# A change to a kernel

A Trainium2 kernel in raw Bass. Each change is traced through the code before it is run; then its result is given, and at the end why.

## The inputs

From the reference program:

~~~python
D_MODEL = 1024
BATCH = 1
SEQ = 512
DEPTH = 2
DEC_BATCH = 1
DEC_SEQ = 64
PAST_LEN = 256
CHUNK = 64
WINDOW = 128
WIN_CHUNKS = WINDOW // CHUNK
HEAD_DIM = 64
N_Q_HEADS = 8
N_KV_HEADS = 2
Q_PER_KV = N_Q_HEADS // N_KV_HEADS
ATT_WIDTH = N_Q_HEADS * HEAD_DIM
KV_WIDTH = N_KV_HEADS * HEAD_DIM
ROPE_THETA = 10000.0
GM_GROUPS = 4
GM_CH = 128
GM_WIDTH = GM_GROUPS * GM_CH
GM_CHUNK = 128
D_MIX = ATT_WIDTH + GM_WIDTH
D_IN = ATT_WIDTH + 2 * KV_WIDTH + 2 * GM_WIDTH
N_EXPERTS = 16
N_EXPERT_GROUPS = 4
EXPERTS_PER_GROUP = N_EXPERTS // N_EXPERT_GROUPS
TOP_K = 2
D_EXPERT = 512
ALPHA = (2 * DEPTH) ** 0.25
BETA = (8 * DEPTH) ** -0.25
LN_EPS = 1e-5
NEG_INF = -1e30
kernel_name = "hymba_swa_sink_gmlp_grouped_moe_stream_step"
_drawn_inputs = setup_inputs
def setup_inputs(seed: int = 0) -> dict:
    key = jax.random.key(seed)
    ks = jax.random.split(key, 24)
    f32 = jnp.float32
    n = lambda k, s: jax.random.normal(k, s, f32)
    cache_len = min(WINDOW, PAST_LEN)
    col_scale = jnp.concatenate([
        jnp.ones((ATT_WIDTH + KV_WIDTH,), f32), jnp.full((KV_WIDTH,), BETA, f32),
        jnp.full((GM_WIDTH,), BETA, f32), jnp.ones((GM_WIDTH,), f32)])
    return {
        "x_prompt": n(ks[0], (BATCH, SEQ, D_MODEL)),
        "x_sample": n(ks[1], (DEC_BATCH, DEC_SEQ, D_MODEL)),
        "cache_k": n(ks[2], (DEPTH, DEC_BATCH, cache_len, N_KV_HEADS, HEAD_DIM)),
        "cache_v": n(ks[3], (DEPTH, DEC_BATCH, cache_len, N_KV_HEADS, HEAD_DIM)),
        "w_in": n(ks[4], (DEPTH, D_MODEL, D_IN)) * (D_MODEL ** -0.5) * col_scale,
        "sinks": 0.5 * n(ks[5], (DEPTH, N_Q_HEADS)),
        "gm_ln_g": 1.0 + 0.02 * n(ks[6], (DEPTH, GM_GROUPS, GM_CH)),
        "gm_ln_b": 0.02 * n(ks[7], (DEPTH, GM_GROUPS, GM_CH)),
        "gm_ws": n(ks[8], (DEPTH, GM_GROUPS, GM_CHUNK, GM_CHUNK)) * (0.5 * GM_CHUNK ** -0.5),
        "gm_bs": 1.0 + 0.1 * n(ks[9], (DEPTH, GM_GROUPS, GM_CHUNK)),
        "out_norm_a": 1.0 + 0.02 * n(ks[10], (DEPTH, ATT_WIDTH)),
        "out_norm_b": 1.0 + 0.02 * n(ks[11], (DEPTH, GM_WIDTH)),
        "w_o": n(ks[12], (DEPTH, D_MIX, D_MODEL)) * (D_MIX ** -0.5) * BETA,
        "ln1_g": 1.0 + 0.02 * n(ks[13], (DEPTH, D_MODEL)),
        "ln1_b": 0.02 * n(ks[14], (DEPTH, D_MODEL)),
        "w_router": n(ks[15], (D_MODEL, N_EXPERTS)) * (D_MODEL ** -0.5),
        "router_bias": 0.01 * n(ks[16], (N_EXPERTS,)),
        "w_gate": n(ks[17], (DEPTH, N_EXPERTS, D_MODEL, D_EXPERT)) * (D_MODEL ** -0.5),
        "w_up": n(ks[18], (DEPTH, N_EXPERTS, D_MODEL, D_EXPERT)) * (D_MODEL ** -0.5) * BETA,
        "w_down": n(ks[19], (DEPTH, N_EXPERTS, D_EXPERT, D_MODEL)) * (D_EXPERT ** -0.5) * BETA,
        "ln2_g": 1.0 + 0.02 * n(ks[20], (DEPTH, D_MODEL)),
        "ln2_b": 0.02 * n(ks[21], (DEPTH, D_MODEL)),
    }
def setup_inputs(seed=0):
    import zlib
    import numpy as np
    out = dict(_drawn_inputs(seed))
    spreads = {}
    factors = {'sinks': 8.0, 'gm_ln_g': 7.362, 'gm_ln_b': 7.668, 'out_norm_a': 5.17, 'out_norm_b': 11.878}
    for name, (base, spread) in spreads.items():
        noise = np.random.default_rng([zlib.crc32(name.encode()), seed]).standard_normal(out[name].shape)
        drawn = base * np.exp(spread * noise) if base else spread * noise
        out[name] = __import__('jax').numpy.asarray(drawn.astype(out[name].dtype))
    for name, factor in factors.items():
        out[name] = (out[name] * factor).astype(out[name].dtype)
    return out
~~~

## The kernel

This version passes the check below. Parts that the changes do not touch are left out, as marked.

~~~python
from contextlib import ExitStack
import numpy as np
import concourse.bass as bass
from concourse import mybir
F32 = mybir.dt.float32
F32R = mybir.dt.float32r
I32 = mybir.dt.int32
BF16 = mybir.dt.bfloat16
U32 = mybir.dt.uint32
ALU = mybir.AluOpType
ACT = mybir.ActivationFunctionType
AX = mybir.AxisListType.X
P = 128
D = 1024
KT_N = D // P
SEQ, DEC, PAST = 512, 64, 256
DEPTH = 2
NT = 5
ROWS = NT * P
HALF = 512
NE = 16
NG = 4
# ... lines 23 to 28 left out
BIG = 1e30
SCALE = 64 ** -0.5
OOB = 1 << 20
UNITS_PROJ = 8
UNITS_WO = 4
EXPERT_UNITS = 6
# ... lines 35 to 41 stand in the diff
SO_MOE = UNITS_PROJ + UNITS_WO
SO_BODY = SO_MOE + 4
SO_LAST = SO_BODY + BODIES * BODY_UNITS
OVB = NE * (BLOCKS - 1)
def fill_plan():
    count = dict.fromkeys("ABCDEFGH", 0)
    at = {}
    def fill(name, bank):
        at[name] = (bank, count[bank], 0)
        count[bank] += 1
    for t in range(NT):
        for h in range(2):
            fill(("xt", t, h), "EF"[h])
# ... lines 55 to 93 left out
        at[name] = (bank, count[bank], 2)
        count[bank] += NE
    return at, count
def build(nc, x_prompt, x_sample, cache_k, cache_v, w_in, sinks, gm_ln_g, gm_ln_b, gm_ws, gm_bs,
# ... lines 98 to 102 left out
    with ctx:
        def sb(name, shape, dt=F32):
            return ctx.enter_context(nc.sbuf_tensor(name, shape, dt))
        def sem(name):
            return ctx.enter_context(nc.semaphore(name))
        def over(base, name, shape, dt=F32, at=0):
            return nc.alloc_sbuf_tensor_at(name, shape, dt, offset=base + at)
# ... lines 110 to 113 left out
        base_t = nc.sbuf_base
        arena_t = sb("arena_t", [P, 2 * KT_N * ROWS])
        base_m = nc.sbuf_base
        arena_m = sb("arena_m", [P, NT * (3 * HALF + 256)])
        table = sb("table", [P, 4, HALF])
        rope = sb("rope", [P, NT, 2, 64])
        ident = sb("ident", [P, P])[:, :]
        small = sb("small", [P, 416])
# ... lines 122 to 126 left out
        xt_lo = over(base_t, "xt_lo", [P, KT_N, ROWS], F32R, 4 * KT_N * ROWS)
        keys_hi = over(base_t, "keys_hi", [P, 7 * P], F32R)
        keys_lo = over(base_t, "keys_lo", [P, 7 * P], F32R, at=3584)
        q_hi = over(base_t, "q_hi", [P, 4, P], F32R, at=7168)
        q_lo = over(base_t, "q_lo", [P, 4, P], F32R, at=9216)
        probs = over(base_t, "probs", [P, 2, 4, 2, 256], at=11264)
        probs_t = over(base_t, "probs_t", [P, 2, 4, P], at=27648)
        mask = over(base_t, "mask", [P, 3, 256], at=31744)
        ws_t = over(base_t, "ws_t", [P, 4, P], at=34816)
        consts = over(base_t, "consts", [P, 3 * P + 46 + 8 * NT])
        x1_t = over(base_t, "x1_t", [P, KT_N, P], at=36864)
        h_hi = over(base_t, "h_hi", [P, 4, 2 * P], F32R)
        h_lo = over(base_t, "h_lo", [P, 4, 2 * P], F32R, at=4096)
        raw_far = over(base_t, "raw_far", [P, RX - RB, 4, HALF], at=8192)
        xe_hi = over(base_t, "xe_hi", [P, KT_N, 2 * P], F32R, at=24576)
        xe_lo = over(base_t, "xe_lo", [P, KT_N, 2 * P], F32R, at=32768)
        before_b = over(base_t, "before_b", [P, P], BF16, at=3584)
        ones_b = over(base_t, "ones_b", [P, P], BF16, at=3840)
        iota_far = over(base_t, "iota_far", [P, P], at=4096)
        pick = over(base_t, "pick", [P, (NT + 1) * NE], BF16, at=4608)
        QB = 4 * NT * HALF
        q = over(base_m, "q", [P, NT, HALF])
        u = over(base_m, "u", [P, NT, HALF], at=QB)
        gv = over(base_m, "gv", [P, NT, HALF], at=2 * QB)
        kv = over(base_m, "kv", [P, NT, 256], at=3 * QB)
        rope_a = over(base_m, "rope_a", [P, HALF], at=QB + 3 * 4 * HALF)
        rope_b = over(base_m, "rope_b", [P, HALF], at=QB + 4 * 4 * HALF)
        mt_hi = over(base_m, "mt_hi", [P, KT_N, P], F32R, at=2 * QB)
        mt_lo = over(base_m, "mt_lo", [P, KT_N, P], F32R, at=2 * QB + 4 * D)
        squares = over(base_m, "squares", [P, HALF], at=2 * QB + 8 * D)
        ln1_shift = over(base_m, "ln1_shift", [P, 2, NT * HALF])[:, :, 0:HALF]
        rows = over(base_m, "rows", [P, 2, D])
# ... lines 159 to 165 stand in the diff
        desc4, valid, invalid = consts[:, c0 + 32:c0 + 36], consts[:, c0 + 36:c0 + 41], consts[:, c0 + 41:c0 + 46]
        parts_f = consts[:, c0 + 46:c0 + 46 + 8 * NT]
        at = [0]
        def sm(*shape):
            n = int(np.prod(shape))
            at[0] += n
# ... lines 172 to 175 left out
        sink, bs, rbias, eps = sm(8), sm(4), sm(NE), sm(1)
# ... lines 177 to 179 left out
        mv, sd, rs = sm(NT, 2), sm(NT), sm(NT)
        sq, rms, rn = sm(NT, 2), sm(NT, 2), sm(NT, 2)
        w12, warm = sm(NT, 2), sm(6)
# ... lines 183 to 190 left out
        sums, col_sums = spare[:, 256:256 + 2 * NE], spare[:, 288:288 + 2 * NE]
        raw_logits, neg_mean = spare[:, 320:320 + NT * NE], spare[:, 400:400 + NT]
        offset, spread_cols = spare[:, 408:408 + NE], spare[:, 424:424 + 4 * NE]
        def rcols(k, n, name):
            return over(base_m, name, [P, n], at=3 * QB + 320 * k)
        score, sel, in_group, sel2, pick1, pick2, rcol = (
            rcols(k, NT * NE, n) for k, n in enumerate(("score", "sel", "in_group", "sel2", "pick1", "pick2", "rcol")))
        group8, best1, group_left, best8, best2, left16 = (
            over(base_m, f"last_{k}", [P, 16], at=3 * QB + 4224 + 64 * k)[:, 0:n] for k, n in enumerate((8, 8, 8, 8, 8, 16)))
        work = over(base_m, "work_wide", [P, 6 * NT * NG], at=3 * QB + 4608)
# ... lines 201 to 203 left out
        first_idx = over(base_m, "first_idx", [P, ON_CHIP], at=2 * QB + 8 * D + 160)
        ranked = over(base_m, "ranked", [P, NT, ON_CHIP], at=2 * QB + 8 * D + 192)
        in_slot = over(base_m, "in_slot", [P, ON_CHIP, NT, P], BF16, at=QB + 4 * HALF)
# ... lines 207 to 212 left out
        x1_dram = nc.dram_tensor("x1_rows", [ROWS, D], F32, kind="Internal").ap()
        y2_dram = nc.dram_tensor("y2_rows", [2 * ROWS, D], F32, kind="Internal").ap()
        slot_dram = nc.dram_tensor("slot_rows", [NSLOT, 2], I32, kind="Internal").ap()
        bank = {b: ctx.enter_context(nc.psum_tensor("bank" + b, [P, HALF], F32)) for b in "ABCDEFGH"}
        filled = {b: sem("filled" + b) for b in "ABCDEFGH"}
        freed = {b: sem("freed" + b) for b in "ABCDEFGH"}
        raw_in = [sem(f"raw_in{i}") for i in range(RX)]
        hi_done = sem("hi_done")
        lo_done = sem("lo_done")
        half_used = sem("half_used")
        x0_in, x1_in, x_in, boot = sem("x0_in"), sem("x1_in"), sem("x_in"), sem("boot")
        go = sem("go")
        held_pool, held_act, held_dve, held_pe, held_sp = (sem("held_" + n) for n in ("pool", "act", "dve", "pe", "sp"))
        x_ready = sem("x_ready")
        layer_in = sem("layer_in")
        ws_in, mask_in, consts_in = sem("ws_in"), sem("mask_in"), sem("consts_in")
        hi_x, hi_m, hi_e, hi_h = sem("hi_x"), sem("hi_m"), sem("hi_e"), sem("hi_h")
        q_done, k_done = sem("q_done"), sem("k_done")
        vn_done = sem("vn_done")
        hi_k, hi_q, tril_done = sem("hi_k"), sem("hi_q"), sem("tril_done")
        top_done, exp_done = sem("top_done"), sem("exp_done")
        norm_done = sem("norm_done")
        kv_out = sem("kv_out")
# ... lines 236 to 242 stand in the diff
        tables_done, w12_done = sem("tables_done"), sem("w12_done")
        score_done, pick_done, slot_done = sem("score_done"), sem("pick_done"), sem("slot_done")
        slots_init, slots_out, idx_in = sem("slots_init"), sem("slots_out"), sem("idx_in")
        in_slot_done, rows_zero = sem("in_slot_done"), sem("rows_zero")
        cur_done = sem("cur_done")
# ... lines 248 to 255 stand in the diff
        block = ctx.enter_context(nc.Block())
        HALVES = UNITS // 2
        def nth(name, l, i=0, c=0):
            b, base, stride = FILL[name]
            return l * NFILL[b] + (i * stride if stride else 0) + (base + c + 1)
        def wait_filled(eng, name, l, i=0, c=0):
            eng.wait_ge(filled[FILL[name][0]], nth(name, l, i, c))
        def wait_free(eng, name, l, i=0, c=0):
            eng.wait_ge(freed[FILL[name][0]], nth(name, l, i, c))
        def wait_read(eng, name, l, i=0, c=0):
            eng.wait_ge(freed[FILL[name][0]], nth(name, l, i, c) + 1)
        def bank_of(name):
            return bank[FILL[name][0]]
        def done(ins, name):
# ... lines 270 to 277 stand in the diff
            return 256 if s in (2, 3) else HALF
        def place(s):
            return s % RB if s < SO_MOE else (s - SO_MOE) % RX
        def raw_unit(s):
            m = place(s)
            return raw[:, m, :, :] if m < RB else raw_far[:, m - RB, :, :]
        def raw_count(l, s, i=0):
            small_units, big_units = SO_MOE // RB, NE * EXPERT_UNITS // RX
            if s < SO_MOE:
                return 16 * (l * (small_units + big_units) + s // RB + 1)
            nth_there = (s - SO_MOE) // RX + 1 + i * (BODY_UNITS // RX)
            if place(s) < RB:
                return 16 * (l * (small_units + big_units) + small_units + nth_there)
            return 16 * (l * big_units + nth_there)
        def wait_place(sp, l, s, i=0):
            back = RB if RB <= s < SO_MOE + RB else RX
            sp.wait_ge(lo_done, unit_no(l, s, i) + 1 + RX - back)
        def wait_half(act, l, s, i=0):
            act.wait_ge(half_used, l * HALVES + i * (BODY_UNITS // 2) + (s // 2 + 1))
        def wait_slot(act, l, s):
            if s < RB:
                return
            old = s - RB
# ... lines 301 to 304 left out
        def split_hi(act, l, s, i=0, after=None, c=0):
            act.wait_ge(raw_in[place(s)], raw_count(l, s, i))
            if after == "half":
                wait_half(act, l, s - RB, i)
            elif after is not None:
# ... lines 310 to 313 left out
            act.activation(w_hi[:, s % RB, :, 0:n], raw_unit(s)[:, :, 0:n], ACT.Copy).then_inc(hi_done, 1)
        def split_lo(dve, l, s, i=0):
            dve.wait_ge(hi_done, unit_no(l, s, i) + 1)
            n = width(s)
            dve.tensor_tensor(w_lo[:, s % RB, :, 0:n], raw_unit(s)[:, :, 0:n],
                              w_hi[:, s % RB, :, 0:n].bitcast(F32), ALU.subtract).then_inc(lo_done, 1)
        def wait_unit(pe, l, s, i=0):
            pe.wait_ge(lo_done, unit_no(l, s, i) + 1 + RX)
        def hi_out(act, name, l, dst, s, i=0, c=0):
            wait_filled(act, name, l, i, c)
            act.activation(dst, bank_of(name)[:, :].rearrange("p (k n) -> p k n", k=4), ACT.Copy).then_inc(s, 1)
        def lo_out(dve, name, l, lo, hi, s, value, i=0):
            dve.wait_ge(s, value)
            read(dve.tensor_tensor(lo, bank_of(name)[:, :].rearrange("p (k n) -> p k n", k=4), hi.bitcast(F32),
                                   ALU.subtract), name)
# ... lines 329 to 339 stand in the diff
                        body(e, b, ran0 + e * (BLOCKS - 1) + b - 1)
# ... lines 341 to 346 stand in the diff
            return past
        @block.sync
        def _(sp):
            def issue(s, dst, src):
                sp.dma_start(dst, src).then_inc(raw_in[place(s)], 16)
            def load(l, s, src, i=0, n=HALF):
# ... lines 353 to 355 left out
                if s == RB:
# ... lines 357 to 362 left out
            def gate_up(l, s, e, i=0):
                for w in (w_gate, w_up):
                    for k in range(2):
                        load_expert(l, s, w[l, e, k * HALF:(k + 1) * HALF, :].rearrange("(t p) n -> p t n", t=4), i)
# ... lines 367 to 372 left out
            past = new_past(sp)
            with sp.Fori(0, DEPTH) as l:
                s = 0
                for c0, n in ((1280, HALF), (HALF, 256), (0, HALF), (768, HALF)):
                    for k in range(2):
                        load(l, s, w_in[l, k * HALF:(k + 1) * HALF, c0:c0 + n], n=n)
# ... lines 379 to 393 left out
                def block_units(e, b, ran):
                    srcs = [w[l, e, k * HALF:(k + 1) * HALF, :] for w in (w_gate, w_up) for k in range(2)]
                    srcs += [w_down[l, e, :, c * HALF:(c + 1) * HALF] for c in range(2)]
                    for n, src in enumerate(srcs):
                        sp.wait_ge(ov_dve, ran * DVE_STEPS + (1, 4, 5, 6, 7, 10)[n])
                        sp.dma_start(raw[:, n % RB, :, :], src.rearrange("(t p) n -> p t n", p=P)).then_inc(ov_unit, 16)
                def units_used(ran):
                    sp.wait_ge(ov_unit, ran * (16 * 6))
                    sp.sem_inc(held_sp, 1)
                    sp.wait_ge(ov_dve, ran * DVE_STEPS)
                    sp.sem_inc(held_sp, 1)
                overflow(sp, l, past, block_units, held_sp, units_used)
            for t in range(NT):
# ... lines 407 to 409 left out
                else:
                    sp.dma_start(y_sample[0], x[0:DEC, 4, :]).then_inc(stores, 16)
            sp.wait_ge(stores, 16 * NT)
        @block.gpsimd
        def _(pool):
            def hold(s, v):
                pool.wait_ge(s, v)
                pool.sem_inc(held_pool, 1)
            pool.memset(eps, EPS).then_inc(go, 1)
            hold(go, 1)
            pool.memset(x[DEC:P, 4, :], 0.0).then_inc(go, 1)
# ... lines 421 to 433 left out
            past = new_past(pool)
            with pool.Fori(0, DEPTH) as l:
# ... lines 436 to 459 left out
                pool.dma_start(gmv_sample[l, 0], gv[0:DEC, 4, :]).then_inc(kv_out, 16)
                pool.dma_start(table[:, 0:2, :], ln1_g[l].rearrange("(a c) -> a c", a=2).partition_broadcast(P)).then_inc(ln1_g_in, 16)
                hold(filled["F"], nth(("mt", 0, 1), l))
                pool.dma_start(ln1_shift, ln1_b[l].rearrange("(a c) -> a c", a=2).partition_broadcast(P)).then_inc(ln1_b_in, 16)
                for t in range(NT):
                    hold(x1_ready, NT * l + t + 1)
                    pool.dma_start(x1_dram[t * P:(t + 1) * P, :], x[:, t, :]).then_inc(x1_out, 16)
                    if t == 0:
# ... lines 468 to 474 left out
                        pool.tensor_scalar(iota_far[:, :], iota, -float(OOB), None, ALU.add).then_inc(tables_done, 1)
                pool.dma_start(table[:, 0:2, :], ln2_g[l].rearrange("(a c) -> a c", a=2).partition_broadcast(P)).then_inc(table2_in, 16)
                pool.dma_start(table[:, 2:4, :], ln2_b[l].rearrange("(a c) -> a c", a=2).partition_broadcast(P)).then_inc(table2_in, 16)
                hold(rows_zero, l + 1)
# ... lines 479 to 483 left out
                def scatter(e):
                    pool.indirect_dma_start(
                        out=y2_dram, out_offset=bass.IndirectOffsetOnAxis(ap=idx[:, e, 0:1].bitcast(U32), axis=0),
                        in_=expert_out[:, e % 2, :], in_offset=None,
                        bounds_check=2 * ROWS - 1, oob_is_err=False).then_inc(out_sent[e % 2], 16)
                hold(x1_out, 16 * NT * (l + 1))
                for e in range(2):
                    hold(cur_done, 3 * l + e + 1)
                    gather(e, cur_src[:, e:e + 1])
                hold(cur_done, 3 * l + 3)
                for e in range(2, ON_CHIP):
                    hold(filled["F"], nth(("xe", 1), l, 0, e - 2))
                    gather(e, cur_src[:, e:e + 1])
                hold(slots_init, 16 * l + 16)
                hold(slot_done, l + 1)
# ... lines 499 to 502 left out
                        .then_inc(slots_out, 16)
                hold(slots_out, 16 * 2 * NT * (l + 1))
                pool.dma_start(idx[:, :, :], slot_dram.rearrange("(e s) o -> s e o", e=NE)[0:P, :, :],
                               allow_slow_non_contiguous=True).then_inc(idx_in, 16)
                hold(idx_in, 16 * l + 16)
# ... lines 508 to 521 stand in the diff
                    pool.indirect_dma_start(
                        out=rows[:, 0, :], out_offset=None, in_=x1_dram,
                        in_offset=bass.IndirectOffsetOnAxis(ap=ov_src[:, 0:1].bitcast(U32), axis=0),
                        bounds_check=ROWS - 1, oob_is_err=False).then_inc(ov_rows, 16)
                    hold(ov_act, ran * ACT_STEPS + 11)
                    hold(ov_dve, ran * DVE_STEPS + 12)
                    pool.indirect_dma_start(
                        out=y2_dram, out_offset=bass.IndirectOffsetOnAxis(ap=ov_pair[:, 0:1].bitcast(U32), axis=0),
# ... lines 530 to 536 stand in the diff
            act.wait_ge(go, 1)
            past = new_past(act)
            def rows_hi_x(l, t):
                for h in range(2):
                    hi_out(act, ("xt", t, h), l, t_cols(xt_hi, h, t), hi_x)
            for t in range(NT):
                rows_hi_x(0, t)
                if t == 0:
                    split_hi(act, 0, 0)
                    act.wait_ge(raw_in[1], 16)
                    act.sem_inc(held_act, 1)
                    act.dma_start(x[:, 1, :], x_prompt[0, P:2 * P, :]).then_inc(x1_in, 16)
                    act.dma_start(x[:, 2:4, :], x_prompt[0, 2 * P:SEQ, :].rearrange("(t p) d -> p t d", p=P)).then_inc(x_in, 16)
                    act.dma_start(x[0:DEC, 4, :], x_sample[0]).then_inc(x_in, 16)
# ... lines 551 to 553 left out
            with act.Fori(0, DEPTH) as l:
# ... lines 555 to 563 left out
                act.activation(gm_sd, gm_var[:, :, 1], ACT.Sqrt, bias=eps).then_inc(gm_sd_done, 1)
# ... lines 565 to 571 left out
                act.sem_inc(held_act, 1)
# ... lines 573 to 584 left out
                def exponentials(t):
                    act.wait_ge(top_done, NT * l + t + 1)
                    for h in range(8):
                        act.activation(probs[:, t % 2, h // 2, h % 2, :], probs[:, t % 2, h // 2, h % 2, :], ACT.Exp,
                                       bias=ntop[:, t % 2, h:h + 1], accum_out=den[:, t % 2, h:h + 1]).then_inc(exp_done, 1)
                    act.activation(esink[:, t % 2, :], sink_top[:, t % 2, :], ACT.Exp).then_inc(exp_done, 1)
                def sums_of_squares(t):
                    if t == 0:
                        wait_read(act, ("gm", NT - 1), l)
                        act.sem_inc(held_act, 1)
                        act.wait_ge(kv_out, 80 * l + 80)
                        act.sem_inc(held_act, 1)
                    wait_read(act, ("o", t), l)
                    act.activation(squares[:, :], q[:, t, :], ACT.Square, scale=HALF ** -0.5,
                                   accum_out=sq[:, t, 0:1])
# ... lines 600 to 602 left out
                    act.activation(rms[:, t, :], sq[:, t, :], ACT.Sqrt, bias=eps).then_inc(rms_done, 1)
                def mixed_hi(t):
                    if t:
                        wait_filled(act, ("wo", 1, t - 1), l)
                        act.sem_inc(held_act, 1)
                    for h in range(2):
                        hi_out(act, ("mt", t, h), l, mt_hi[:, 4 * h:4 * h + 4, :], hi_m)
                def root(t):
                    act.wait_ge(var1_done, NT * l + t + 1)
                    act.activation(sd[:, t:t + 1], mv[:, t, 1:2], ACT.Sqrt, bias=eps).then_inc(sd1_done, 1)
# ... lines 613 to 654 left out
                act.sem_inc(held_act, 1)
# ... lines 656 to 665 left out
                act.activation(rows.rearrange("p a (b n) -> p (a b) n", n=P), ident.unsqueeze(1).to_broadcast([P, 2 * KT_N, P]),
                               ACT.Copy, scale=0.0).then_inc(rows_zero, 1)
# ... lines 668 to 678 left out
                def expert_rows_out(i, c):
                    act.wait_ge(out_free[c % 2], l * (NE // 2) + i + (c // 2 + 1))
                    act.sem_inc(held_act, 1)
# ... lines 682 to 713 left out
                act.sem_inc(held_act, 1)
                for t in range(NT):
                    ins = act.activation(x[:, t, :], x[:, t, :], ACT.Copy, scale=ALPHA)
                ins.then_inc(scaled, 1)
                expert_rows_out(0, NE - 1)
                def block_act(e, b, ran):
                    def hi(dst, src, after):
                        act.wait_ge(ov_pe, ran * PE_STEPS + after)
                        act.activation(dst, src, ACT.Copy).then_inc(ov_act, 1)
                    def unit_hi(n):
                        act.wait_ge(ov_unit, 16 * (ran * 6 + n + 1))
                        act.activation(w_hi[:, n % RB, :, :], raw[:, n % RB, :, :], ACT.Copy).then_inc(ov_act, 1)
# ... lines 726 to 729 left out
                    act.wait_ge(ov_pe, ran * PE_STEPS + 3)
# ... lines 731 to 734 left out
                    act.wait_ge(ov_pe, ran * PE_STEPS + 6)
                    act.activation(expert_out[:, 0, 0:HALF], bank["C"][:, :], ACT.Copy).then_inc(ov_act, 1)
                    act.wait_ge(ov_sent, 16 * (ran + 1))
                overflow(act, l, past, block_act, held_act)
                with act.If(l < DEPTH - 1):
                    for s in range(RB):
                        if s % 2:
                            wait_filled(act, "down1", l, 0, NE - 2 + s // 2)
                        else:
                            wait_half(act, l, UNITS - RB + s)
                        split_hi(act, l + 1, s)
                act.activation(warm[:, 0:1], eps, ACT.Sqrt)
                act.wait_ge(out_free[0], (NE // 2) * (l + 1) + 1)
                act.sem_inc(held_act, 1)
                act.wait_ge(out_free[1], (NE // 2) * (l + 1) + 1)
# ... lines 750 to 772 stand in the diff
                    tail(False)
        @block.vector
        def _(dve):
            dve.sem_inc(lo_done, RX)
            past = new_past(dve)
            def heads(ap, n):
                return ap.rearrange("p (h c d) -> p h c d", h=n, c=2)
            def rotate(psum, n, t, dst, name):
# ... lines 781 to 784 left out
                dve.tensor_tensor(a.rearrange("p (h d) -> p h d", h=n), psum.rearrange("p (h d) -> p h d", h=n), cos, ALU.mult)
                src, dst4 = heads(psum, n), heads(b, n)
                dve.tensor_tensor(dst4[:, :, 0, :], src[:, :, 1, :], sin[:, 0, :].unsqueeze(1).to_broadcast([P, n, 32]), ALU.mult)
                last = dve.tensor_tensor(dst4[:, :, 1, :], src[:, :, 0, :], sin[:, 1, :].unsqueeze(1).to_broadcast([P, n, 32]), ALU.mult)
                if name is not None:
# ... lines 790 to 794 left out
                return dve.tensor_tensor(dst, a, b, ALU.add)
            def row_stats(t):
                for h in range(2):
                    dve.bn_stats(stats[:, t % 2, h, :], x[:, t, h * HALF:(h + 1) * HALF])
                dve.drain()
                return dve.bn_aggr(mv[:, t, :], stats[:, t % 2, :, :])
            def rows_lo_x(l, t):
                for h in range(2):
                    lo_out(dve, ("xt", t, h), l, t_cols(xt_lo, h, t), t_cols(xt_hi, h, t), hi_x, 2 * NT * l + (2 * t + h + 1))
# ... lines 804 to 811 left out
            dve.sem_inc(held_dve, 1)
            with dve.Fori(0, DEPTH) as l:
# ... lines 814 to 833 left out
                dve.sem_inc(held_dve, 1)
                for t in range(NT):
# ... lines 836 to 849 left out
                    dve.tensor_tensor(gv[:, t, :], gv[:, t, :], table[:, 1, :], ALU.add).then_inc(vn_done, 1)
# ... lines 851 to 862 left out
                def scores_out(t):
# ... lines 864 to 879 left out
                    dve.tensor_tensor(sink_top[:, t % 2, :], sink, top[:, t % 2, :], ALU.subtract).then_inc(top_done, 1)
# ... lines 881 to 894 left out
                def rms_norm(t):
# ... lines 896 to 898 left out
                    for b, v in enumerate((q, u)):
                        dve.scalar_tensor_tensor(out=v[:, t, :], in0=v[:, t, :], scalar=rn[:, t, b:b + 1],
                                                 in1=table[:, 2 + b, :], op0=ALU.mult, op1=ALU.mult).then_inc(norm_done, 1)
# ... lines 902 to 909 left out
                def centre(t, gain):
                    xt = x[:, t, :].rearrange("p (a c) -> p a c", a=2)
                    dve.scalar_tensor_tensor(out=xt, in0=xt, scalar=mv[:, t, 0:1], in1=gain, op0=ALU.subtract, op1=ALU.mult)
                def spread(t, shift):
                    dve.reciprocal(rs[:, t:t + 1], sd[:, t:t + 1])
                    dve.drain()
                    xt = x[:, t, :].rearrange("p (a c) -> p a c", a=2)
                    return dve.scalar_tensor_tensor(out=xt, in0=xt, scalar=rs[:, t:t + 1], in1=shift, op0=ALU.mult, op1=ALU.add)
                def layer_norm(t):
                    row_stats(t).then_inc(var1_done, 1)
                    dve.drain()
                    if t == 0:
                        dve.wait_ge(ln1_g_in, 16 * l + 16)
                        dve.sem_inc(held_dve, 1)
# ... lines 924 to 928 left out
                    spread(t, ln1_shift).then_inc(x1_ready, 1)
                def gains():
                    wait_filled(dve, "wst", l)
                    dve.sem_inc(held_dve, 1)
# ... lines 933 to 939 left out
                def sums_out():
                    wait_filled(dve, "sums", l)
                    read(dve.tensor_copy(col_sums, bank_of("sums")[:, 0:2 * NE]), "sums")
# ... lines 943 to 959 left out
                dve.sem_inc(held_dve, 1)
# ... lines 961 to 987 left out
                NB = NT - 1
                NC = NB * NE
                def tiles(v, n=NB):
                    return v.rearrange("p (t e) -> p t e", t=n)
                def over_experts(v, n=NB):
                    return v.unsqueeze(2).to_broadcast([P, n, NE])
                def over_tiles(v, n=NB):
                    return v.unsqueeze(1).to_broadcast([P, n, NE])
                row_stats(NB - 1).then_inc(var1_done, 1)
# ... lines 997 to 1000 left out
                spread(NB - 1, ln1_shift).then_inc(x1_ready, 1)
# ... lines 1002 to 1009 left out
                dve.tensor_tensor(logits[:, 0:NC], logits[:, 0:NC], spread_cols, ALU.add).then_inc(logit_done, 1)
                dve.wait_ge(tables_done, l + 1)
                dve.sem_inc(held_dve, 1)
# ... lines 1013 to 1028 left out
                def first_max(dst, src, n, order, tmp, m, nt=NB):
                    s3, d3, t3 = (v.rearrange("p (a b) -> p a b", b=n) for v in (src, dst, tmp))
                    m = m[:, 0:nt]
                    dve.tensor_reduce(m, s3, AX, ALU.max)
                    dve.drain()
                    dve.tensor_tensor(t3, s3, m.unsqueeze(2).to_broadcast([P, nt, n]), ALU.is_equal)
                    dve.drain()
                    dve.tensor_tensor(t3, t3, order.unsqueeze(1).to_broadcast([P, nt, n]), ALU.mult)
                    dve.drain()
                    dve.tensor_reduce(m, t3, AX, ALU.max)
                    dve.drain()
                    dve.tensor_tensor(d3, t3, m.unsqueeze(2).to_broadcast([P, nt, n]), ALU.is_equal)
                    dve.drain()
                ma, s1, s2, ssum, srec, sl1, sl2 = (r[:, :] for r in r5[0:7])
# ... lines 1043 to 1064 left out
                dve.bn_aggr(mv[:, r, :], stats[:, 0, :, :]).then_inc(var1_done, 1)
# ... lines 1066 to 1086 left out
                xt = x[:, r, :].rearrange("p (a c) -> p a c", a=2)
                dve.drain()
                dve.scalar_tensor_tensor(out=xt, in0=xt, scalar=rs[:, r:NT], in1=ln1_shift,
                                         op0=ALU.mult, op1=ALU.add).then_inc(x1_ready, 1)
# ... lines 1091 to 1101 left out
                last_in = in_group[:, r * NE:]
# ... lines 1103 to 1111 left out
                dve.tensor_scalar(pick[:, r * NE:NT * NE], left16, -8 * BIG, valid[:, r:NT], ALU.is_equal, ALU.mult).then_inc(pick_done, 1)
# ... lines 1113 to 1117 left out
                def slots_of(e):
                    dve.tensor_tensor(in_slot[:, e, :, :], iota_far[:, :].unsqueeze(1).to_broadcast([P, NT, P]),
                                      ranked[:, :, e].unsqueeze(2).to_broadcast([P, NT, P]), ALU.is_equal).then_inc(in_slot_done, 1)
                def sources(e, n):
                    wait_filled(dve, ("index", e), l)
                    read(dve.tensor_reduce(first_idx[:, e:e + n], bank_of(("index", e))[:, 0:4 * n].rearrange("p (e b) -> p e b", e=n),
                                           AX, ALU.add), ("index", e))
                    dve.drain()
                    dve.tensor_scalar(cur_src[:, e:e + n], first_idx[:, e:e + n], far, 0.5, ALU.add, ALU.mult).then_inc(cur_done, 1)
# ... lines 1127 to 1129 left out
                split_lo(dve, l, 12)
# ... lines 1131 to 1134 left out
                def hidden_out(i, c):
                    wait_read(dve, "gate", l, i, c)
                    wait_filled(dve, "up", l, i, c)
                    read(dve.tensor_tensor(hidden[:, c % 2, :], act_gate[:, c % 2, :], bank_of("up")[:, :], ALU.mult), "up")
# ... lines 1139 to 1141 left out
                split_lo(dve, l, 13)
                slots_of(2)
                rows_lo(0, 0)
                slots_of(3)
                split_lo(dve, l, 14)
                split_lo(dve, l, 15)
                sources(2, 2)
# ... lines 1149 to 1158 stand in the diff
                read(dve.tensor_copy(count_max[:, :], ma[:, 0:1]), "rank")
                def picked(dst, src, v):
                    dve.tensor_tensor(work[:, 0:NT * NE], src, v[:, :], ALU.mult)
                    dve.drain()
                    dve.tensor_reduce(dst, work[:, 0:NT * NE].rearrange("p (t e) -> p t e", t=NT), AX, ALU.add)
                    dve.drain()
                picked(sl1, rcol[:, :], pick1)
                picked(sl2, rcol[:, :], pick2)
                for j, sl in enumerate((sl1, sl2)):
                    dve.scalar_tensor_tensor(out=local[:, j::2], in0=invalid, scalar=far, in1=sl, op0=ALU.mult, op1=ALU.add)
# ... lines 1169 to 1171 left out
                split_lo(dve, l, SO_BODY + 2)
                split_lo(dve, l, SO_BODY + 3)
                def round_of(i, c, s):
                    split_lo(dve, l, s + 4, i)
                    split_lo(dve, l, s + 5, i)
                    hidden_lo(i, c - 1)
                    split_lo(dve, l, s + 6, i)
                    hidden_out(i, c)
                    split_lo(dve, l, s + 7, i)
                with dve.Fori(0, BODIES) as i:
                    for c in (1, 2):
# ... lines 1183 to 1185 left out
                        split_lo(dve, l, s + 8, i)
                        split_lo(dve, l, s + 9, i)
                round_of(0, NE - 1, SO_LAST)
                hidden_lo(0, NE - 1)
                picked(s1, score[:, :], pick1)
                picked(s2, score[:, :], pick2)
                dve.tensor_tensor(ssum, s1, s2, ALU.add)
                dve.drain()
                dve.tensor_tensor(ssum, ssum, padding, ALU.add)
                dve.drain()
                dve.reciprocal(srec, ssum)
                dve.drain()
                dve.tensor_tensor(w12[:, :, 0], s1, srec, ALU.mult)
                dve.tensor_tensor(w12[:, :, 1], s2, srec, ALU.mult).then_inc(w12_done, 1)
                def block_dve(e, b, ran):
                    def lo(dst, src, hi, after):
                        dve.wait_ge(ov_act, ran * ACT_STEPS + after)
                        dve.tensor_tensor(dst, src, hi.bitcast(F32), ALU.subtract).then_inc(ov_dve, 1)
                    def unit_lo(n, after):
                        lo(w_lo[:, n % RB, :, :], raw[:, n % RB, :, :], w_hi[:, n % RB, :, :], after)
                    dve.wait_ge(ov_idx, 16 * (ran + 1))
                    dve.tensor_copy(ov_src[:, :], ov_pair[:, 1:2]).then_inc(ov_dve, 1)
                    for h in range(2):
# ... lines 1209 to 1211 left out
                    dve.wait_ge(ov_act, ran * ACT_STEPS + 7)
                    dve.wait_ge(ov_pe, ran * PE_STEPS + 4)
                    dve.tensor_tensor(hidden[:, 0, :], act_gate[:, 0, :], bank["B"][:, :], ALU.mult).then_inc(ov_dve, 1)
                    lo(h_lo[:, :, 0:P], bank["G"][:, :].rearrange("p (k n) -> p k n", k=4), h_hi[:, :, 0:P], 8)
                    for n in (4, 5):
                        unit_lo(n, 5 + n)
# ... lines 1218 to 1254 stand in the diff
                    tail(False)
        @block.tensor
        def _(pe):
            for b in "ABCDEFGH":
                pe.sem_inc(freed[b], 1)
            pe.wait_ge(x0_in, 16 * 2)
# ... lines 1261 to 1266 left out
            def product(name, col, units, n, last=None, a_hi=xt_hi, a_lo=xt_lo, then=None):
                out = bank_of(name)[:, 0:n]
                steps = [(slot, k0 + j, j) for slot, k0 in units for j in range(4)]
                for m, (slot, k, j) in enumerate(steps):
                    for a, w in ((a_hi, w_hi), (a_hi, w_lo), (a_lo, w_hi)):
                        ins = pe.matmul(out, a[:, k, col:col + P], w[:, slot, j, 0:n],
                                        start=(m == 0 and a is a_hi and w is w_hi),
                                        stop=(m == len(steps) - 1 and a is a_lo))
                    if last is not None and m == 3:
                        ins.then_inc(half_used, 1)
                    if then is not None:
# ... lines 1278 to 1292 left out
            def head(l):
                turn_rows(l, 0)
                for t in range(NT):
                    if 2 <= t + 1 < NT:
                        turn_rows(l, t + 1)
                    wait_read(pe, ("xt", t, 1), l)
# ... lines 1299 to 1301 left out
            past = new_past(pe)
# ... lines 1303 to 1305 left out
            with pe.Fori(0, DEPTH) as l:
# ... lines 1307 to 1413 left out
                for t in range(NT + 3):
# ... lines 1415 to 1427 left out
                    if t == NT + 1:
                        wait_free(pe, "sums", l)
# ... lines 1430 to 1445 left out
                pe.wait_ge(tables_done, l + 1)
# ... lines 1447 to 1526 left out
                def block_pe(e, b, ran):
# ... lines 1528 to 1531 left out
                    def three_pass(out, a_hi, a_lo, units, after):
                        pe.wait_ge(ov_dve, ran * DVE_STEPS + after)
# ... lines 1534 to 1539 left out
                    pe.wait_ge(ov_rows, 16 * (ran + 1))
# ... lines 1541 to 1544 left out
                    pe.wait_ge(ov_dve, ran * DVE_STEPS + 8)
# ... lines 1546 to 1610 left out
~~~

## The check

Each version is built for the chip and then run in the instruction-level simulator with its race detector on. The run must end, and the outputs must be finite and agree with the reference within bounds. A version can fail by a data race, a semaphore race, a deadlock, NaN or inf, wrong values, a read of memory that it has not written, or a refusal by the build. The simulator fills memory that was never written with NaN and refuses most reads of bytes that still belong to an earlier tile.

## Change 1, to the kernel above

~~~diff
--- before.py
+++ after.py
@@ -35,7 +35,6 @@
 BODY_UNITS = 2 * EXPERT_UNITS
 BODIES = (NE - 2) // 2
 UNITS = UNITS_PROJ + UNITS_WO + NE * EXPERT_UNITS
-YB = 4
 ON_CHIP = 4
 RB = 4
 RX = 6
@@ -159,7 +158,9 @@
         expert_out = over(base_m, "expert_out", [P, 2, D], at=QB)
         act_gate = over(base_m, "act_gate", [P, 2, HALF], at=2 * QB)
         hidden = over(base_m, "hidden", [P, 2, HALF], at=2 * QB + 8 * HALF)
-        y_rows = over(base_m, "y_rows", [P, YB, 2, D])
+        y_first = over(base_t, "y_first", [P, NT - 1, D], at=8192)
+        y_first_last = over(base_m, "y_first_last", [P, D])
+        y_second = over(base_m, "y_second", [P, NT, D], at=8 * HALF)
         before, ones, iota = consts[:, 0:P], consts[:, P:2 * P], consts[:, 2 * P:3 * P]
         c0 = 3 * P
         desc16, slot0 = consts[:, c0:c0 + 16], consts[:, c0 + 16:c0 + 32]
@@ -236,7 +237,7 @@
         ln1_g_in, ln1_b_in, table2_in = sem("ln1_g_in"), sem("ln1_b_in"), sem("table2_in")
         gm_var_done, gm_sd_done, rms_done, var1_done, sd1_done = (
             sem(n) for n in ("gm_var_done", "gm_sd_done", "rms_done", "var1_done", "sd1_done"))
-        var2_done, sd2_done = (sem(n) for n in ("var2_done", "sd2_done"))
+        mean_done, square_done, sd2_done = (sem(n) for n in ("mean_done", "square_done", "sd2_done"))
         scaled = sem("scaled")
         x1_ready, x1_out = sem("x1_ready"), sem("x1_out")
         ln1_t_in, gained_done, logit_done = sem("ln1_t_in"), sem("gained_done"), sem("logit_done")
@@ -248,8 +249,8 @@
         rows_in = [sem("rows_in0"), sem("rows_in1")]
         out_sent = [sem("out_sent0"), sem("out_sent1")]
         out_free = [sem("out_free0"), sem("out_free1")]
-        y_in = [sem(f"y_in{i}") for i in range(YB)]
-        y_used = sem("y_used")
+        y_first_in = [sem(f"y_first_in{t}") for t in range(NT)]
+        y_second_in = [sem(f"y_second_in{t}") for t in range(NT)]
         stores = sem("stores")
         ov_pe, ov_act, ov_dve = sem("ov_pe"), sem("ov_act"), sem("ov_dve")
         ov_unit, ov_idx, ov_rows, ov_sent = sem("ov_unit"), sem("ov_idx"), sem("ov_rows"), sem("ov_sent")
@@ -270,8 +271,6 @@
             ins.then_inc(filled[FILL[name][0]], 1)
         def read(ins, name):
             ins.then_inc(freed[FILL[name][0]], 1)
-        def y_count(l, t):
-            return 16 * ((NT + YB - 1 - t % YB) // YB * l + (t // YB + 1))
         def unit_no(l, s, i=0):
             return l * UNITS + s + i * BODY_UNITS
         def width(s):
@@ -329,11 +328,13 @@
         def t_cols(buf, h, c):
             return buf[:, 4 * h:4 * h + 4, c * P:(c + 1) * P]
         PE_STEPS, ACT_STEPS, DVE_STEPS = 7, 11, 12
-        def overflow(eng, l, past, body, apart, close=None):
+        def overflow(eng, l, past, body, apart, close=None, begin=None, otherwise=None):
             eng.wait_ge(slot_done, l + 1)
             eng.sem_inc(apart, 1)
             most = eng.value_load(count_max[0:1, 0:1], min_val=0, max_val=ROWS)
             with eng.If(most > P):
+                if begin is not None:
+                    begin()
                 ran0 = eng.snap(past, min_val=0, max_val=DEPTH * OVB)
                 with eng.Fori(0, NE) as e:
                     with eng.Fori(1, BLOCKS) as b:
@@ -341,6 +342,9 @@
                 if close is not None:
                     close(ran0 + OVB)
                 eng.reg_add(past, past, OVB)
+            if otherwise is not None:
+                with eng.Else():
+                    otherwise()
         def new_past(eng):
             past = eng.alloc_register("past")
             eng.reg_mov(past, 0)
@@ -508,14 +512,28 @@
                 def gather_next(e):
                     hold(filled["F"], nth(("xe", 1), l, 0, e - 2))
                     gather(e, idx[:, e, 1:2])
-                for e in range(NE):
-                    if e + 4 < NE:
-                        gather_next(e + 4)
+                def send(e):
                     for c in range(2):
                         hold(freed["CD"[c]], nth(f"down{c}", l, 0, e) + 1)
                     scatter(e)
                     hold(out_sent[e % 2], 16 * (l * (NE // 2) + e // 2 + 1))
                     pool.sem_inc(out_free[e % 2], 1)
+                for e in range(NE - 1):
+                    if e + 4 < NE:
+                        gather_next(e + 4)
+                    send(e)
+                def first_outputs():
+                    hold(lo_done, RX + UNITS * (l + 1))
+                    for t in range(NT):
+                        n = P if t < 4 else DEC
+                        pool.dma_start(y_first[0:n, t, :] if t < 4 else y_first_last[0:n, :],
+                                       y2_dram[2 * P * t:2 * P * t + 2 * n, :].rearrange("(p j) n -> p j n", j=2)[:, 0, :]) \
+                            .then_inc(y_first_in[t], 16)
+                def outputs_last(ran):
+                    first_outputs()
+                def outputs_early():
+                    first_outputs()
+                    send(NE - 1)
                 def block_rows(e, b, ran):
                     pool.dma_start(ov_pair[:, :], slot_dram[bass.ds(e * CAP + b * P, P), :]).then_inc(ov_idx, 16)
                     hold(ov_dve, ran * DVE_STEPS + 1)
@@ -530,7 +548,7 @@
                         in_=expert_out[:, 0, :], in_offset=None,
                         bounds_check=2 * ROWS - 1, oob_is_err=False).then_inc(ov_sent, 16)
                     hold(ov_sent, 16 * (ran + 1))
-                overflow(pool, l, past, block_rows, held_pool)
+                overflow(pool, l, past, block_rows, held_pool, outputs_last, lambda: send(NE - 1), outputs_early)
             pool.wait_ge(kv_out, 16 * 5 * DEPTH)
         @block.scalar
         def _(act):
@@ -750,23 +768,23 @@
                 act.sem_inc(held_act, 1)
                 act.wait_ge(w12_done, l + 1)
                 act.sem_inc(held_act, 1)
-                for t in range(YB):
+                for t in range(NT):
                     n = P if t < 4 else DEC
-                    act.dma_start(y_rows[0:n, t % YB, :, :],
-                                  y2_dram[2 * P * t:2 * P * t + 2 * n, :].rearrange("(p j) n -> p j n", j=2)).then_inc(y_in[t % YB], 16)
+                    act.dma_start(y_second[0:n, t, :], y2_dram[2 * P * t:2 * P * t + 2 * n, :]
+                                  .rearrange("(p j) n -> p j n", j=2)[:, 1, :]).then_inc(y_second_in[t], 16)
                 def tail(more):
                     def spread(t):
-                        act.wait_ge(var2_done, NT * l + t + 1)
-                        act.activation(sd[:, t:t + 1], mv[:, t, 1:2], ACT.Sqrt, bias=eps).then_inc(sd2_done, 1)
+                        act.wait_ge(mean_done, NT * l + t + 1)
+                        act.activation(y_second[:, t, :], x[:, t, :], ACT.Square, bias=mv[:, t, 0:1],
+                                       accum_out=mv[:, t, 1:2]).then_inc(square_done, 1)
+                        act.drain()
+                        act.activation(sd[:, t:t + 1], mv[:, t, 1:2], ACT.Sqrt, scale=1.0 / D, bias=eps).then_inc(sd2_done, 1)
                     spread(0)
-                    act.wait_ge(y_used, NT * l + 1)
-                    act.dma_start(y_rows[0:DEC, 0, :, :],
-                                  y2_dram[8 * P:8 * P + 2 * DEC, :].rearrange("(p j) n -> p j n", j=2)).then_inc(y_in[0], 16)
                     for t in range(NT):
+                        if t + 1 < NT:
+                            spread(t + 1)
                         if more:
                             rows_hi_x(l + 1, t)
-                        if t + 1 < NT:
-                            spread(t + 1)
                 with act.If(l < DEPTH - 1):
                     tail(True)
                 with act.If(l > DEPTH - 2):
@@ -1149,10 +1167,15 @@
                 split_lo(dve, l, SO_BODY)
                 rows_lo(0, 1)
                 split_lo(dve, l, SO_BODY + 1)
-                first_max(pick1[:, r * NE:], last_in, NE, desc16, work[:, 0:NE], ma, 1)
+                dve.tensor_tensor(tiles(work[:, 0:NT * NE], NT), tiles(pick[:, 0:NT * NE], NT), over_tiles(desc16, NT), ALU.mult)
+                dve.drain()
+                dve.tensor_reduce(ma, tiles(work[:, 0:NT * NE], NT), AX, ALU.max)
+                dve.drain()
+                dve.tensor_tensor(tiles(pick1[:, :], NT), tiles(work[:, 0:NT * NE], NT), over_experts(ma, NT), ALU.is_equal)
+                dve.drain()
                 dve.tensor_scalar(pick1[:, r * NE:], pick1[:, r * NE:], valid[:, r:NT], None, ALU.mult)
                 dve.drain()
-                dve.tensor_tensor(pick2[:, r * NE:], pick[:, r * NE:NT * NE], pick1[:, r * NE:], ALU.subtract)
+                dve.tensor_tensor(pick2[:, :], pick[:, 0:NT * NE], pick1[:, :], ALU.subtract)
                 dve.tensor_tensor(tiles(rcol[:, :], NT), tiles(bank_of("rank")[:, 0:NT * NE], NT), over_tiles(slot0, NT), ALU.add)
                 dve.tensor_reduce(ma[:, 0:1], bank_of("rank")[:, NT * NE:(NT + 1) * NE], AX, ALU.max)
                 dve.drain()
@@ -1218,37 +1241,51 @@
                     dve.wait_ge(ov_pe, ran * PE_STEPS + 7)
                     dve.tensor_copy(expert_out[:, 0, HALF:D], bank["D"][:, :]).then_inc(ov_dve, 1)
                 overflow(dve, l, past, block_dve, held_dve)
+                def add_output(t, j, y, **sums):
+                    return dve.scalar_tensor_tensor(out=x[:, t, :], in0=y, scalar=w12[:, t, j:j + 1], in1=x[:, t, :],
+                                                    op0=ALU.mult, op1=ALU.add, **sums)
+                def add_first(t):
+                    dve.wait_ge(y_first_in[t], 16 * l + 16)
+                    dve.sem_inc(held_dve, 1)
+                    add_output(t, 0, y_first[:, t, :] if t < 4 else y_first_last[:, :])
                 def add_second(t):
-                    n = P if t < 4 else DEC
-                    if t == 0:
-                        dve.wait_ge(scaled, l + 1)
-                        dve.sem_inc(held_dve, 1)
-                    dve.wait_ge(y_in[t % YB], y_count(l, t))
-                    dve.scalar_tensor_tensor(out=x[0:n, t, :], in0=y_rows[0:n, t % YB, 0, :], scalar=w12[0:n, t, 0:1],
-                                             in1=x[0:n, t, :], op0=ALU.mult, op1=ALU.add)
-                    dve.drain()
-                    dve.scalar_tensor_tensor(out=x[0:n, t, :], in0=y_rows[0:n, t % YB, 1, :], scalar=w12[0:n, t, 1:2],
-                                             in1=x[0:n, t, :], op0=ALU.mult, op1=ALU.add).then_inc(y_used, 1)
-                    dve.drain()
-                    row_stats(t).then_inc(var2_done, 1)
+                    dve.wait_ge(y_second_in[t], 16 * l + 16)
+                    dve.sem_inc(held_dve, 1)
+                    add_output(t, 1, y_second[:, t, :], accum_out=mv[:, t, 0:1])
+                    dve.drain()
+                    dve.tensor_scalar(mv[:, t, 0:1], mv[:, t, 0:1], -1.0 / D, None, ALU.mult).then_inc(mean_done, 1)
                 def normalise(t):
                     dve.wait_ge(sd2_done, NT * l + t + 1)
                     spread(t, table[:, 2:4, :]).then_inc(x_ready, 1)
                 with dve.If(l < DEPTH - 1):
-                    for s in range(RB):
+                    for s in range(RB - 1):
                         split_lo(dve, l + 1, s)
                 def tail(more):
                     dve.wait_ge(table2_in, 32 * l + 32)
                     dve.sem_inc(held_dve, 1)
+                    dve.wait_ge(scaled, l + 1)
+                    dve.sem_inc(held_dve, 1)
                     for t in range(NT):
-                        add_second(t)
+                        add_first(t)
+                    dve.drain()
+                    def centre_2(t):
+                        dve.drain()
+                        xt = x[:, t, :].rearrange("p (a c) -> p a c", a=2)
+                        dve.scalar_tensor_tensor(out=xt, in0=xt, scalar=mv[:, t, 0:1], in1=table[:, 0:2, :],
+                                                 op0=ALU.add, op1=ALU.mult)
+                    add_second(0)
+                    for t in range(NT):
+                        if t + 1 < NT:
+                            add_second(t + 1)
+                        dve.wait_ge(square_done, NT * l + t + 1)
+                        dve.sem_inc(held_dve, 1)
+                        centre_2(t)
                         if more and t:
                             rows_lo_x(l + 1, t - 1)
-                        dve.drain()
-                        centre(t, table[:, 0:2, :])
                         normalise(t)
                     if more:
                         rows_lo_x(l + 1, NT - 1)
+                        split_lo(dve, l + 1, RB - 1)
                 with dve.If(l < DEPTH - 1):
                     tail(True)
                 with dve.If(l > DEPTH - 2):
~~~

### Trace

1. Hunks in diff order.
   - `YB` goes.
   - `y_rows` becomes `y_first` (base_t+8192), `y_first_last` (base_m+0) and `y_second` (base_m+4096).
   - `var2_done` becomes `mean_done` and `square_done`.
   - `y_in`/`y_used` become `y_first_in[5]` and `y_second_in[5]`; `y_count` goes.
   - `overflow` gains `begin` and an `Else`.
   - Pool: sends 0..14 stay, send 15 moves into the branches, and the first-output loads are added.
   - ACT: five `y_second` loads, then Square with `accum_out`, drain, Sqrt.
   - DVE routing: `pick1`/`pick2` are rebuilt for all five tiles.
   - DVE tail: first adds, second adds with a sum, mean, centre, normalise; `split_lo` of unit 3 moves after the tail.

2. Bytes. `y_first` is 4·1024·4 = 16384, so 8192..24576 of arena_t. `raw_far` is 2·4·512·4 = 16384 at 8192, the same range; `xe_hi` starts at 24576. `y_second` is 5·4096 at 4096, so 4096..24576 of arena_m; `hidden` starts at 2·10240+4096 = 24576. `y_first_last` is 0..4096, which is `rows[:, 0, :]`. The routing columns start at 30720. The new buffers do not overlap each other.

3. Is `raw_far` still in use when Pool loads `y_first`? Pool does `hold(lo_done, RX + UNITS * (l + 1))`. UNITS = 8+4+96 = 108. SO_LAST = 16+7·12 = 100, so the last split is s = 107, giving 107+1+6 = 114 for l=0. That matches 6+108, so every unit is split. Before that split DVE ran `hidden_out(i, c)` for expert 15, which waits on gate and up. The products from `xe`, and hence the transposes of its gathered rows, are finished. `rows[:, 0, :]` is free too.

4. Can the next layer overwrite `y_first`? `xt_hi` covers 0..20480 and `xt_lo` starts at 20480, so both overlap it. ACT writes `xt_hi` after PE transposes x, which needs `x_ready`. DVE increments that only after all five `add_first`. The `xt_lo` writes follow on DVE. Units 0..3 of the next layer go to `raw`, not `raw_far`. Closed.

5. Do the first outputs exist before expert 15 is sent? The new `pick1` takes the maximum of `pick * desc16`. If `desc16` descends, as its name and use in `first_max` indicate, this is the lower-numbered chosen expert. It is at most 14, since two distinct experts are chosen. `pick2 = pick - pick1` is the other. `sl1`, `sl2`, `s1` and `s2` all come from the same `pick1`/`pick2`, so slots and weights swap together and the sum is unchanged. Each earlier `send` ends with `hold(out_sent[e % 2], ...)`, so j=0 rows have landed.

6. Padding rows of tile 4: `pick` is zero, so work and its maximum are 0 and `is_equal` gives all ones. The kept multiply by `valid[:, r:NT]` restores zeros, and `pick2` is 0-0. `work` has 120 columns and 80 are used. Each dependent pair has a drain. `pick` at 4608 lies in the `h_lo` columns for odd c; the earlier code read its last tile at the same point, before the body rounds. Closed as far as printed.

7. Does scatter 15 collide with the `y_first` reads in flight in `outputs_early`? Those loads read rows with j=0. Expert 15 can only be the second pick, so its destinations are odd rows 2·token+1, and unused slots are out of bounds. The touched bytes are disjoint. A detector that charged an indirect scatter with all of `y2_dram` would object; the code does not settle that. The slot scatters, ten in count, are covered after their loop by one `hold(slots_out, 16 * 2 * NT * (l + 1))`, though their loop is partly left out.

8. Overflow branch: `begin` runs send 15, the blocks hold `ov_sent` each, then `close` loads the first outputs. Both branches increment `y_first_in[t]` once by 16, matching `16 * l + 16`. ACT's expert 15 rows need `out_free[1]` from expert 13, already sent, so moving send 15 past `value_load` makes no cycle.

9. `y_second`: ACT waits `out_free[0]` and `out_free[1]` at 8(l+1)+1, which includes send 15, then `w12_done`, which follows `hidden_lo(0, NE - 1)`. So `expert_out`, `act_gate` and `rows` are finished. An overflow block's scatter is awaited on ACT by `ov_sent`. Closed.

10. DVE now reads 128 partitions of tile 4 while the DMAs write 64. For `y_first_last` the rest holds `rows`, zeroed by the scale 0.0 activation and then gathered. For `y_second[:, 4]` at 20480 it holds `act_gate`, written on all partitions. Both are finite. Padding weights are 0·srec with `padding` added to the sum, so the product adds zero. No NaN.

11. Statistics. `accum_out` sums x after the second add; a drain, then times -1/D. Square with this bias gives squared deviations, and Sqrt with scale 1/D and eps gives sd. `centre_2` adds the negative mean. An ACT drain separates the accumulator from Sqrt. The Trainium skill (VectorE: DVE Perf Modes) warns that a same-engine [P,1] statistic is read stale without separation; here `dve.drain()` stands before the mean scaling and inside `centre_2`. `square_done` precedes the x overwrite, and `mean_done` follows DVE's read of `y_second[t]`.

12. Tail interleaving. ACT: spread 0, spread 1, rows_hi 0, spread 2, rows_hi 1, and so on. DVE: second 0, second 1, square 0, normalise 0; then second 2, square 1, rows_lo 0, normalise 1. Square 1 needs mean 1, already given; rows_lo 0 needs rows_hi 0, which follows spread 1 and x_ready 0. Middle trip t=2: second 3, square 2; spread 2 had mean 2 from the previous trip. Last trip t=4: no further second, square 4 done, rows_lo 3, then normalise 4. Counts are one per tile per layer. No cycle between ACT and DVE.

13. Unit 3's low split now follows the whole tail. Would PE need it before turning the later rows? Units 0 and 1 are the first column group (1280), units 2 and 3 the second. If `head` multiplies only the first group per tile, PE reaches all transposes. The head's product lines are left out. SP's reload of that place, s=7, waits later and nothing in the tail waits on it. ACT splits unit 3 high before its tail. A cycle would appear only if the head used units 2 and 3.

14. Semaphores grow by six (twelve new against six removed), far from visible trouble. Five loads replace five; `x` scaling is still awaited by `scaled`.

15. Weighing: no printed line yields a certain fault. The riskiest new access is the early read of `y2_dram` beside scatter 15, closed by the lower-index `pick1` with the hold in each `send`. Leftover risks are the detector's treatment of that scatter and the unit 3 move with the unseen head. The forecast is a pass.

Verdict before the run: it passes the check (chance of passing: 75 in 100).

### Result

The version failed with a data race.

~~~text
RaceCondition: Single-core race (core 0)
READ(small) without proper synchronization with prior op WRITE(small) which is DVE instruction #529, but this READ is only synchronized with DVE instructions through #528.
Prior Instruction I-3189 : DVE TensorTensor out=[dt.float32@small_set+255:[[416, 128], [2, 5]]] in=[dt.float32@r5_1_106_set:[[5, 128], [1, 5]], dt.float32@r5_4_109_set:[[5, 128], [1, 5]]] op=AluOpType.mult 
Current Instruction I-3312 : DVE TensorScalarPtr out=[dt.float32@x_set:[[5120, 128], [1, 1024]]] in=[dt.float32@y_first_84_set:[[4096, 128], [1, 1024]], dt.float32@small_set+255:[[416, 128], [1, 1]], dt.float32@x_set:[[5120, 128], [1, 1024]]] op0=AluOpType.mult reverse0=False op1=AluOpType.add reverse1=False apply_transpose=False is_tensor_scalar_addr=False is_scalar_tensor_tensor=True is_tensor_tensor_scan=False negate_second_output=False 
~~~

## Trying a fix

The message names two DVE instructions. The earlier, #529, multiplies `s1` by `srec` and writes `w12[:, :, 0]`, five columns at `small_set+255` with step 2. The later, I-3312, is `add_first(0)`, whose per-partition scalar `w12[:, 0, 0:1]` is that first column. The last printed drain before the write covers only the reciprocal. Before the change, the tail waited on `y_in`, filled by DMAs that ACT issued after waiting on `w12_done`. Now Pool issues the `y_first` loads behind `lo_done`, incremented before the weights are written, so `y_first_in` carries no such order. `scaled` carries none either. A repair must complete the `w12[:, :, 0]` write before the first adds. A drain directly after both weight writes serves both tails. `add_second` is already ordered: its ACT loads follow `w12_done`.

~~~diff
--- before.py
+++ after.py
@@ -1221,4 +1221,5 @@
                 dve.tensor_tensor(w12[:, :, 0], s1, srec, ALU.mult)
                 dve.tensor_tensor(w12[:, :, 1], s2, srec, ALU.mult).then_inc(w12_done, 1)
+                dve.drain()
                 def block_dve(e, b, ran):
                     def lo(dst, src, hi, after):
~~~

The drain completes both `w12` writes before `overflow` and either tail, so all five first adds read finished weights. It changes no semaphore count and no buffer, and it waits only for DVE work already issued, so it brings no cycle. The remaining risk is a second fault behind this one: the detector's treatment of scatter 15 beside the `y_first` loads, or the late low split of unit 3 with the unprinted head. A pass is more likely than not. Chance of passing: 72 in 100.

The patched version read memory that it had not written, or went out of bounds.

~~~text
RuntimeError: Attempt to read data for sbuf tensor y_first_last_85 (id: 56) accessed memory that's potentially conflicting with
  - rows_80 (line 108, 
~~~

### A second try, on top of the first

The first fault no longer shows; another one that it hid now does. The message, cut after its first item, refuses a read of `y_first_last_85` because its bytes may still belong to `rows_80`. Both start at base_m, and `y_first_last` covers `rows[:, 0, :]`. For t = 4 Pool loads `n = DEC` = 64 partitions, yet `add_first(4)` reads all 128, so partitions 64 to 127 still belong to `rows`. Step 10 argued that they are finite, which does not make them the new tensor's bytes. The same slip stands in `add_second(4)`: `y_second[:, 4, :]` is loaded on 64 partitions over `act_gate`, at 20480. The code before the change used `0:n`. A repair can bound both adds, accumulator included, by the loaded rows. Doing so in `add_output` serves both; loading 128 rows would exceed `y2_dram`.

~~~diff
--- before.py
+++ after.py
@@ -1244,5 +1244,6 @@
                 overflow(dve, l, past, block_dve, held_dve)
                 def add_output(t, j, y, **sums):
-                    return dve.scalar_tensor_tensor(out=x[:, t, :], in0=y, scalar=w12[:, t, j:j + 1], in1=x[:, t, :],
+                    n = P if t < 4 else DEC
+                    return dve.scalar_tensor_tensor(out=x[0:n, t, :], in0=y[0:n, :], scalar=w12[0:n, t, j:j + 1], in1=x[0:n, t, :],
                                                     op0=ALU.mult, op1=ALU.add, **sums)
                 def add_first(t):
@@ -1253,5 +1254,6 @@
                     dve.wait_ge(y_second_in[t], 16 * l + 16)
                     dve.sem_inc(held_dve, 1)
-                    add_output(t, 1, y_second[:, t, :], accum_out=mv[:, t, 0:1])
+                    n = P if t < 4 else DEC
+                    add_output(t, 1, y_second[:, t, :], accum_out=mv[0:n, t, 0:1])
                     dve.drain()
                     dve.tensor_scalar(mv[:, t, 0:1], mv[:, t, 0:1], -1.0 / D, None, ALU.mult).then_inc(mean_done, 1)
~~~

Both adds now read only partitions that the DMAs wrote. Padding rows keep their scaled `x` and the mean of the first norm, which `bn_aggr` wrote on all partitions. Their values stay finite, with `eps` under the root, and they are neither stored to an output nor routed. The full-width Square writes `y_second` without reading it. Counts are unchanged. The remaining risks are scatter 15 beside the early loads, unit 3 with the unprinted head, and numerical bounds. Chance of passing: 77 in 100.

The patched version passed the check.

The run confirms both mends together; the patched version was not run on a chip. The drain cures the missing order, and the `0:n` bounds end the reads of unloaded partitions. No overlap of the change is taken back; padding rows only keep a mean that is not their own. A drain before `add_first(0)` would also serve. "loading 128 rows would exceed `y2_dram`" is false: 2·128·4 + 256 = 1280 = `2 * ROWS`, which just fits.

## Why change 1 failed

The deciding rule of the first fault is the race message's, and the Trainium skill (VectorE: DVE Perf Modes) agrees: a same-engine read-after-write needs ordering. Before the change that order came back to DVE through ACT's `w12_done` wait and `y_in`. The same page measures that one intervening DVE op removes the stale read. The `w12[:, :, 1]` write stands between, so a chip would likely read correctly (not run); that is measured, not guaranteed.

The second fault has another rule, from the check: most reads are refused while their bytes still belong to an earlier tile, whatever they hold. A new tensor over old memory owns only what was written through it. Before the change both adds stopped at `0:n`, the rows that the DMAs had loaded.

The trace in hindsight. Step 11 cited the right rule, that a `[P,1]` operand is read stale without separation, but applied it only to the mean: "here `dve.drain()` stands before the mean scaling and inside `centre_2`". The other scalar operand, `w12[:, t, j:j + 1]`, was never traced. Step 9 placed `w12_done`, yet only as ACT's guard for `y_second`; it did not ask what had carried that order back to DVE. Step 3 found that the last hold before Pool's loads is for the split of s = 107, which DVE does before it writes the weights. Together these gave the first fault before the run.

Step 10 saw the second one, 128 partitions read where 64 are loaded, and even named `rows` and `act_gate` as the owners of the rest. It then asked only whether the values were finite, although the check also refuses bytes of an earlier tile. Step 15 therefore ranked the wrong access as riskiest and was wrong that no printed line yields a certain fault. Its leftover risks, scatter 15 and the move of unit 3, did not stop the patched version.

The counts of step 2, step 3 and twelve new semaphores against six removed hold. Step 14's "Five loads replace five" holds for ACT alone: with Pool's five `y_first` loads, ten loads replace five.

To carry over. When a load moves to another issuing engine or behind another wait, list every order its old completion wait also carried, including an engine's order with its own earlier writes, and check each operand of the first consumer, scalars included, for a drain or wait after its last write. When a consumer is widened, check that every partition it reads was written through that tensor; finite leftovers are not enough.
